# A change to a kernel

A Trainium2 kernel in raw Bass. Each change is traced through the code before it is run; then its result is given, and at the end why.

## The inputs

From the reference program:

~~~python
D_MODEL = 1024
BATCH = 1
SEQ = 512
DEPTH = 2
HEAD_DIM = 64
GROUP_HEADS = 4
GROUP_WIDTH = GROUP_HEADS * HEAD_DIM
N_GROUPS = 4
MIX_WIDTH = N_GROUPS * GROUP_WIDTH
BLOCK = 128
NEG_INF = -1e30
FOX_H = GROUP_HEADS
FOX_BIAS_INIT = 3.0
MLA_H = GROUP_HEADS
MLA_Q_RANK = D_MODEL // 4
MLA_KV_RANK = D_MODEL // 8
MLA_NOPE = HEAD_DIM
MLA_ROPE = HEAD_DIM // 2
MLA_V = HEAD_DIM
ROPE_THETA = 10000.0
SB_H = GROUP_HEADS
SWA_H = GROUP_HEADS
SWA_KV_H = 2
WINDOW = 128
D_FF = ((8 * D_MODEL + 767) // 768) * 256
ALPHA = (2.0 * DEPTH) ** 0.25
BETA = (8.0 * DEPTH) ** -0.25
SPLIT_SIZES = (
    FOX_H * HEAD_DIM, FOX_H * HEAD_DIM, FOX_H * HEAD_DIM, FOX_H,
    MLA_Q_RANK, MLA_KV_RANK, MLA_ROPE,
    SB_H * HEAD_DIM, SB_H * HEAD_DIM, SB_H * HEAD_DIM,
    SWA_H * HEAD_DIM, SWA_KV_H * HEAD_DIM, SWA_KV_H * HEAD_DIM,
)
IN_WIDTH = sum(SPLIT_SIZES)
MIX_WIDTH_2 = D_MODEL
DA_WIDTH = MIX_WIDTH_2 // 2
SC_WIDTH = MIX_WIDTH_2 // 4
DA_HEAD_DIM = 64
Q_BLOCK = 128
def setup_inputs(seed=0):
    out = dict(first_inputs(seed))
    for name, value in second_inputs(seed + 1).items():
        if name != "x":
            out[name + "_2"] = value
    return out
def setup_inputs(seed=0):
    import zlib
    import numpy as np
    out = dict(_drawn_inputs(seed))
    spreads = {}
    factors = {'fox_b_f': 26.392,
     'mla_g_q': 8.0,
     'mla_g_kv': 4.183,
     'swa_sinks': 3.68,
     'mix_g': 2.832,
     'ffn1_norm_2': 4.28,
     'lam_k1_2': 5.857,
     'lam_k2_2': 8.0,
     'subln_gain_2': 20.45,
     'lru_conv_b_2': 13.626,
     'lru_ba_2': 170.939,
     'lru_bx_2': 64.0,
     'ffn2_norm_2': 6.345,
     'final_norm_2': 21.102,
     'mix_norm_2': 3.077,
     'lru_wa_2': 3.109}
    for name, (base, spread) in spreads.items():
        noise = np.random.default_rng([zlib.crc32(name.encode()), seed]).standard_normal(out[name].shape)
        drawn = base * np.exp(spread * noise) if base else spread * noise
        out[name] = __import__('jax').numpy.asarray(drawn.astype(out[name].dtype))
    for name, factor in factors.items():
        out[name] = (out[name] * factor).astype(out[name].dtype)
    return out
~~~

## The kernel

This version passes the check below. Parts that the changes do not touch are left out, as marked.

~~~python
from contextlib import ExitStack, contextmanager
import math
import numpy as np
import concourse.bass as bass
from concourse import mybir
F32 = mybir.dt.float32
F32R = mybir.dt.float32r
ALU = mybir.AluOpType
ACT = mybir.ActivationFunctionType
AX = mybir.AxisListType
P = 128
D = 1024
# ... lines 13 to 15 left out
DC = D // P
TT = S // P
# ... lines 18 to 20 left out
ALPHA = (2.0 * DEPTH) ** 0.25
# ... lines 22 to 24 left out
UNIT = 8 * P
# ... lines 26 to 31 left out
C1 = dict(mix_g=0, ln1_g=8, ln1_b=16, ln2_g=24, ln2_b=32, g_q=40, g_kv=42, b_f=43, sink=44)
N1 = 48
C2 = dict(ffn1=0, mix=8, ffn2=16, sc_w=24, lru_w=30, lru_b=38, ba=40, bx=42, lam=44, subln=46,
# ... lines 35 to 40 stand in the diff
        self.known = known or {}
# ... lines 42 to 64 left out
        for key in mine:
# ... lines 66 to 69 left out
    def done(self, key, n=1):
        assert key not in self.events, (self.name, key)
        self.total += n
        self.events[key] = [self.total, {}]
        self.open[-1].append(key)
        self.counts.found[self.name] = self.events
        return self.sem, n
# ... lines 77 to 85 left out
    def after(self, key):
        return self.sem, self.number(key)
    def before(self, key):
        return self.sem, self.number(key) - self.credit
    def carried(self, first, again):
        known = self.counts.known
        if not known:
            return self.sem, 1
        (start, _), (later, loops) = known[self.name][first], known[self.name][again]
        name, _, i = self.counts.loops[-1]
        each = loops[name][0]
        assert later == start + each, (self.name, first, again)
        return self.sem, start + i * each
# ... lines 99 to 104 left out
def build(nc, t, known):
    counts = Counts(known)
    loop = counts.loop
    with ExitStack() as ctx:
# ... lines 109 to 114 left out
        def signal(name, credit=0):
            s = Signal(counts, ctx.enter_context(nc.semaphore(name)), name, credit)
            counts.signals.append(s)
            return s
        resid = sb("resid", [P, DC, S])
# ... lines 120 to 126 left out
        ones = sb("ones", [P, P])
        zero = sb("zero", [P, 1])
        par1 = sb("par1", [P, N1])
        par2 = sb("par2", [P, N2 + 2])
        small = sb("small", [P, 128])
        cum = sb("cum", [4, S])
        scale_by = sb("scale_by", [P, S])
        diag = sb("diag", [P, 4 * TT, P])
        work = sb("work", [P, 4, S])
        xn_hi, xn_lo = overlay(("xn_hi", [P, DC, S], F32R), ("xn_lo", [P, DC, S], F32R))
        probs_t, probs, aug_q, aug_k = overlay(
            ("probs_t", [P, 2, TT, S], F32), ("probs", [P, 3, S], F32),
            ("aug_q", [P, 4, S], F32R), ("aug_k", [P, S], F32R))
        probs2_t, probs2 = overlay(("probs2_t", [P, 2, TT, S], F32), ("probs2", [P, 6, S], F32))
# ... lines 141 to 150 left out
        (mix2, da_k, da_v, sc_c, sc_x, sc_b, lru_x, lru_g, xr, gate_r, gate_i, lru_a, lru_w, t5) = overlay(
            ("mix2", [P, DC, S], F32), ("da_k", [P, 4, S], F32), ("da_v", [P, TT, S], F32),
            ("sc_c", [P, 2, S], F32), ("sc_x", [P, 2, S], F32), ("sc_b", [P, 2, S], F32),
            ("lru_x", [P, 2, S], F32), ("lru_g", [P, 2, S], F32), ("xr", [P, 2, S], F32),
            ("gate_r", [P, 2, S], F32), ("gate_i", [P, 2, S], F32), ("lru_a", [P, 2, S], F32),
            ("lru_w", [P, 4, P], F32), ("t5", [P, 8, 256], F32))
        _, mix_hi, mix_lo = overlay(("mix2_again", [P, DC, S], F32), ("mix_hi", [P, DC, S], F32R),
                                    ("mix_lo", [P, DC, S], F32R))
# ... lines 159 to 164 left out
        bank_s = [ctx.enter_context(nc.psum_tensor(f"bank_s{i}", [P, S], F32)) for i in range(4)]
        stat_bank = bank_s[3]
# ... lines 167 to 180 left out
        sums = signal("sums")
        scores_ready = signal("scores_ready")
        turned = signal("turned")
        a_read = signal("a_read", 2)
        s_read = signal("s_read", 4)
        x_hi = signal("x_hi")
        squared = signal("squared")
# ... lines 188 to 191 left out
        v_read = signal("v_read", 2)
        x_lo = signal("x_lo")
        value = signal("value")
        centered = signal("centered")
        scaled = signal("scaled")
# ... lines 197 to 202 stand in the diff
        @block.sync
# ... lines 204 to 231 left out
        def _(pe):
            def a_bank(key):
                pe.wait_ge(*a_read.before(key))
                return bank_a[a_read.slot(key, 2)]
# ... lines 236 to 258 left out
            def is_split(tag):
                return lambda c: x_lo.after((tag, c))
            def project_rows(tag, n_units, cols):
                per = DC // n_units
                banks = [a_bank((tag, 0)), v_bank((tag, 1)), a_bank((tag, 2)), v_bank((tag, 3))]
                for n in range(n_units):
                    u = unit((tag, "unit", n))
                    for tile in range(TT):
                        cut = slice(tile * P, (tile + 1) * P)
                        for k in range(per):
                            c = n * per + k
                            mm = mm3(banks[tile][:, 0:cols], xn_hi[:, c, cut], xn_lo[:, c, cut],
                                     *w_tile(u, k, cols), c == 0, c == DC - 1)
# ... lines 272 to 306 stand in the diff
                    for f in range(FC):
                        i = c * FC + f
                        if i % 8 == 0:
                            u = unit((tag, "wd", i // 8))
                        if c == 0:
                            pe.wait_ge(*x_lo.after((tag, "h", f % 2)))
                        mm = mm3(b[:, :], *w_tile(u, i % 8), h_hi[:, f, :], h_lo[:, f, :], f == 0, f == FC - 1)
                        if i % 8 == 7:
# ... lines 315 to 331 stand in the diff
                with loop(pe, tag, FC // 2 - 1):
# ... lines 333 to 346 stand in the diff
                    if 2 <= n < len(items) + 2:
# ... lines 348 to 353 stand in the diff
                b = v_bank((tag, "out", h))
                for j in range(TT):
                    end = min((j + 2) * P, S) if banded else S
                    mm = pe.matmul(b[rows, j * P:end], v(j, h), pt[:, h % 2, j, j * P:end],
                                   start=(j == 0), stop=True, skip_group_check=True)
                mm.then_inc(*sums.done((tag, "out", h)))
            def half(n):
                return slice(n * HD, (n + 1) * HD)
            def fox():
                def scores(item):
# ... lines 364 to 369 left out
                    pe.matmul(b[:, i * P:n], ident_r[:, :], mask_r[:, :], start=False, stop=True,
                              skip_group_check=True).then_inc(*scores_ready.done(key))
                pe.wait_ge(*act_step.after("aug"))
# ... lines 373 to 378 stand in the diff
                    key = ("mla", h, i)
                    n, cut = (i + 1) * P, slice(i * P, (i + 1) * P)
                    b = s_bank(key)
                    pe.matmul(b[:, 0:n], mla_q[0:96, h, cut], mla_k[0:96, h, 0:n], start=True, stop=True)
# ... lines 383 to 389 stand in the diff
                    key = ("swa", h, i)
                    lo, n, cut, r = max(i - 1, 0) * P, (i + 1) * P, slice(i * P, (i + 1) * P), half(h // 2)
# ... lines 392 to 395 left out
                    pe.matmul(b[:, 0:n - lo], ident_r[:, :], alibi[:, h, 256 - (n - lo):256],
# ... lines 397 to 403 stand in the diff
                    key = ("stick", h, i)
                    n, r = (i + 1) * P, half(h % 2)
                    b = s_bank(key)
                    pe.matmul(b[:, 0:n], qmix[r, 4 + h // 2, i * P:n], sb_k[r, h // 2, 0:n], start=True, stop=True)
# ... lines 408 to 414 stand in the diff
                    n, cut = (i + 1) * P, slice(i * P, (i + 1) * P)
                    lo = max(i - 1, 0) * P
                    for m in range(2):
# ... lines 418 to 420 left out
                        pe.matmul(b[:, lo:n], ident[:, :], t5[:, 2 * h + m, 256 - (n - lo):256],
                                  start=False, stop=True, skip_group_check=True
# ... lines 423 to 429 stand in the diff
            pe.wait_ge(*dve_step.after("rel_rows"))
# ... lines 431 to 434 left out
            with loop(pe, "layer1", DEPTH):
                project("kr", v_bank, lambda c: x_lo.carried(("in1", c), ("ln2", c)))
                for n in range(3):
# ... lines 438 to 446 stand in the diff
                project_rows("fv", 2, 256)
# ... lines 448 to 480 left out
                for n, tiles in enumerate(UV_TILES):
# ... lines 482 to 486 left out
                    mm.then_inc(*(sums.done(("uv", n)) if n < 2 else w_used.done("ukv")))
                fox()
# ... lines 489 to 514 stand in the diff
                    project(("lx", n), v_bank)
# ... lines 516 to 536 left out
                for n in range(2):
                    unit(("pad", n))
                    pe.matmul(stat_bank[:, 2:4], ones[:, :], ones[:, 0:2], start=True, stop=True
# ... lines 540 to 553 stand in the diff
            def a_bank(key):
# ... lines 555 to 564 stand in the diff
                               ).then_inc(*rooted.done(tag))
# ... lines 566 to 590 stand in the diff
                    if c < DC:
# ... lines 592 to 598 left out
            def ffn(tag):
                def hidden(k, at, gate, up, h):
                    act.wait_ge(*w_used.after((tag, gate, k)))
                    act.activation(work[:, k, :], a_bank((tag, gate, k))[:, :], ACT.Silu
                                   ).then_inc(*a_read.done((tag, gate, k)))
                    act.wait_ge(*v_read.after((tag, up, k)))
                    act.activation(h_hi[:, at, :], work[:, 2 + k:3 + k, :], ACT.Copy
                                   ).then_inc(*x_hi.done((tag, h, k)))
                for k in range(2):
                    hidden(k, slice(k, k + 1), "gate0", "up0", "h0")
                with loop(act, tag, FC // 2 - 1) as i:
                    for k in range(2):
                        hidden(k, bass.ds(i * 2 + (2 + k), 1), "gate", "up", "h")
# ... lines 612 to 631 left out
            def keep_turned(tag, n, pt, blocks):
# ... lines 633 to 638 left out
                act.activation(pt[:, h % 2, lo:i + 1, i * P:(i + 1) * P],
# ... lines 640 to 651 stand in the diff
                               ("bucket_of", bucket_of[0:BUCKETS + 1, :])):
# ... lines 653 to 668 left out
            with loop(act, "layer1", DEPTH) as l:
# ... lines 670 to 672 left out
                act.dma_start(mla_v[:, :, :], t["alibi"]).then_inc(*par_in.done("tables1", 16))
# ... lines 674 to 680 stand in the diff
                act.activation(alibi[:, :, :], mla_v[:, :, :], ACT.Copy).then_inc(*act_step.done("alibi_r"))
# ... lines 682 to 708 left out
                for n, tiles in enumerate(UV_TILES):
                    k = len(tiles)
                    act.wait_ge(*(sums.after(("uv", n)) if n < 2 else w_used.after("ukv")))
                    act.activation(mla_v[:, tiles[0]:tiles[0] + k, :],
                                   a_bank(("uv", n))[:, 0:k * 256].rearrange("p (t c) -> p t c", t=k),
                                   ACT.Copy).then_inc(*a_read.done(("uv", n)))
# ... lines 715 to 721 stand in the diff
                        key, w = ("stick", *heads[n]), (heads[n][1] + 1) * P
# ... lines 723 to 725 left out
                        if n >= 2:
                            act.wait_ge(*dve_step.after(("stick", *heads[n - 2], "products")))
# ... lines 728 to 737 stand in the diff
# ... lines 738 to 741 left out
            with loop(act, "layer2", DEPTH) as l:
# ... lines 743 to 780 left out
                for n in range(len(heads) + 2):
                    if n < len(heads):
                        h, i = heads[n]
                        for m in range(2):
# ... lines 785 to 792 stand in the diff
                gained("rms3", C2["ffn2"], lambda c: act.wait_ge(*v_read.after(("wout", c))))
# ... lines 794 to 800 left out
        def _(dve):
            def v_bank(key):
                return bank_v[v_read.slot(key, 2)]
            def step(ins, key):
                ins.then_inc(*dve_step.done(key))
                dve.wait_ge(*dve_step.after(key))
# ... lines 807 to 810 left out
            def diagonals(tag, groups, column):
                for g in range(groups):
                    for tile in range(TT):
                        j = g * TT + tile
# ... lines 815 to 831 stand in the diff
                        g, last = c // per, c % per == per - 1
                        if c % per == 0:
                            dve.wait_ge(*sums.after((tag, "spread", g)))
                        if c >= 4:
                            dve.wait_ge(*x_lo.after((tag, c - 4)))
                        dve.scalar_tensor_tensor(out=work[:, c % 4, :], in0=source(c), scalar=par(c), in1=bank_s[g][:, :],
                                                 op0=ALU.mult, op1=ALU.mult
# ... lines 839 to 846 stand in the diff
                dve.wait_ge(*x_hi.after((tag, c)))
# ... lines 848 to 864 stand in the diff
                        dve.tensor_tensor(resid[:, c, :], resid[:, c, :], bank_s[0][:, :], ALU.mult
# ... lines 866 to 868 left out
            def ffn(tag):
                def hidden(k, at, gate, up, h):
                    dve.wait_ge(*a_read.after((tag, gate, k)))
                    dve.wait_ge(*w_used.after((tag, up, k)))
                    dve.tensor_tensor(work[:, 2 + k, :], work[:, k, :], v_bank((tag, up, k))[:, :], ALU.mult
                                      ).then_inc(*v_read.done((tag, up, k)))
                    hidden_lo(tag, k, at, h)
                for k in range(2):
                    hidden(k, slice(k, k + 1), "gate0", "up0", "h0")
                with loop(dve, tag, FC // 2 - 1) as i:
                    for k in range(2):
                        hidden(k, bass.ds(i * 2 + (2 + k), 1), "gate", "up", "h")
# ... lines 881 to 900 left out
            def down(tag, first, second, swap, after_chunk=None):
                for c in range(DC):
                    key = (tag, "down", c)
                    end = c * FC + FC - 1
                    dve.wait_ge(*(w_used.after((tag, "wd", end // 8)) if end % 8 == 7 else sums.after(key)))
                    b = v_bank(key)
                    if swap:
                        ins = dve.scalar_tensor_tensor(out=resid[:, c, :], in0=b[:, :], scalar=second,
                                                       in1=resid[:, c, :], op0=ALU.mult, op1=ALU.add)
                    else:
                        ins = dve.scalar_tensor_tensor(out=resid[:, c, :], in0=resid[:, c, :], scalar=first,
                                                       in1=b[:, :], op0=ALU.mult, op1=ALU.add)
                    ins.then_inc(*v_read.done(key))
                    if after_chunk:
                        after_chunk(c)
            def keep(key, ready, out, rows=slice(0, P), n=S):
                dve.wait_ge(*ready.after(key))
                dve.tensor_copy(out, v_bank(key)[rows, 0:n]).then_inc(*v_read.done(key))
# ... lines 919 to 925 stand in the diff
# ... lines 926 to 939 left out
                    if n >= 4 and heads[n - 4][1] == TT - 1:
# ... lines 941 to 946 stand in the diff
# ... lines 947 to 956 left out
            with loop(dve, "layer1", DEPTH):
# ... lines 958 to 966 left out
                dve.wait_ge(*v_read.after("kr"))
# ... lines 968 to 973 stand in the diff
                                  ).then_inc(*dve_step.done(("lat", "var")))
# ... lines 975 to 1023 left out
                for h in range(4):
                    r = slice(h * ROPE, (h + 1) * ROPE)
                    ins = dve.tensor_tensor(work[64:96, h, :], b[r, :], rope[r, 1, :], ALU.mult)
                ins.then_inc(*v_read.done(("uq", 4)))
                dve.wait_ge(*v_read.after(("uq", 4)))
                for h in range(4):
                    dve.tensor_tensor(mla_q[64:96, h, :], mla_q[64:96, h, :], work[64:96, h, :], ALU.add
# ... lines 1031 to 1037 stand in the diff
                        key, w, k = ("stick", h, i), (i + 1) * P, (n - 1) % 2
# ... lines 1039 to 1044 left out
                                          ).then_inc(*probs_ready.done(key))
# ... lines 1046 to 1061 stand in the diff
                gained_lo("first", C2["ffn1"], c)
            with loop(dve, "layer2", DEPTH):
                ffn_scaled("ffn1", "rms1")
                down("ffn1", 1.0, 0.5, True, lambda c: gained_lo("rms2", C2["mix"], c))
                for m, (q, k) in enumerate((("lq1", "lk1"), ("lq2", "lk2"))):
                    ins = dve.tensor_tensor(small[0:HD, 64 + m:65 + m], par2[0:HD, C2[q]:C2[q] + 1],
# ... lines 1068 to 1118 left out
                step(dve.tensor_scalar(small[:, 127:128], col(par2, C2, "subln"), par2[:, N2 + 1:N2 + 2], None, ALU.mult),
                     "subln")
# ... lines 1121 to 1145 left out
                for n in range(len(heads) + 4):
# ... lines 1147 to 1153 left out
                    if 1 <= n <= len(heads):
# ... lines 1155 to 1162 left out
                        dve.scalar_tensor_tensor(out=probs2[:, slot, 0:w], in0=probs2[:, slot + 1, 0:w],
                                                 scalar=small[:, 97 + k:98 + k], in1=probs2[:, slot, 0:w],
                                                 op0=ALU.mult, op1=ALU.add).then_inc(*probs_ready.done(("diff", h, i)))
# ... lines 1166 to 1172 stand in the diff
                    dve.wait_ge(*w_used.after(("wout", c)))
# ... lines 1174 to 1181 left out
                dve.scalar_tensor_tensor(out=resid[:, c, :], in0=resid[:, c, :], scalar=col(par2, C2, "final", c),
                                         in1=scale_by[:, :], op0=ALU.mult, op1=ALU.mult).then_inc(*scaled.done(("final", c)))
# ... lines 1184 to 1189 left out
    per = UNIT // w.shape[1]
# ... lines 1191 to 1196 left out
    tiles = down.reshape(FC, P, DC, P).transpose(1, 2, 0, 3).reshape(P, FC, UNIT)
# ... lines 1198 to 1206 left out
        cut = dict(zip("fq fk fv fg cq ckv kr sq sk sv wq wk wv".split(), np.split(
            w, np.cumsum([256, 256, 256, 4, 256, 128, 32, 256, 256, 256, 256, 128]), axis=1)))
        first = np.zeros((D, P), np.float32)
# ... lines 1210 to 1226 left out
        wo = a["w_o"][l].copy()
# ... lines 1228 to 1241 left out
    par1 = np.zeros((DEPTH, P, N1), np.float32)
# ... lines 1243 to 1248 left out
        mix_g = a["mix_g"][l].copy()
# ... lines 1250 to 1257 left out
        for name, source in (("ffn1", "ffn1_norm_2"), ("mix", "mix_norm_2"), ("ffn2", "ffn2_norm_2"),
                             ("lru_b", "lru_conv_b_2"), ("lam", "lru_lambda_2"), ("subln", "subln_gain_2")):
# ... lines 1260 to 1277 left out
    at = np.arange(P)
    f32 = np.float32
    causal = np.where(at[None, :] <= at[:, None], 0.0, NEG).astype(f32)
# ... lines 1281 to 1301 left out
    par1, par2, lru_w = _parameters(a)
# ... lines 1303 to 1325 left out
~~~

## The check

Each version is built for the chip and then run in the instruction-level simulator with its race detector on. The run must end, and the outputs must be finite and agree with the reference within bounds. A version can fail by a data race, a semaphore race, a deadlock, NaN or inf, wrong values, a read of memory that it has not written, or a refusal by the build. The simulator fills memory that was never written with NaN and refuses most reads of bytes that still belong to an earlier tile.

## Change 1, to the kernel above

~~~diff
--- before.py
+++ after.py
@@ -35,6 +35,7 @@
           final=47, lq1=55, lk1=56, lq2=57, lk2=58)
 N2 = 59
 UV_TILES = ((0, 1), (2,), (3,))
+GROUPS = ("fox", "mla", "stick", "swa")
 T5W = 3 * P
 class Counts:
     def __init__(self, known):
@@ -197,6 +198,7 @@
         diag_ready = signal("diag_ready")
         row_max = signal("row_max")
         probs_ready = signal("probs_ready")
+        added = signal("added")
         product = signal("product")
         dve_step = signal("dve_step")
         block = ctx.enter_context(nc.Block())
@@ -272,35 +274,32 @@
                         if n == n_units - 1 and tile < TT - 1:
                             mm.then_inc(*sums.done((tag, tile)))
                     mm.then_inc(*w_used.done((tag, "unit", n)))
-            def token_sums(key, tiles, n, first, last):
+            def token_sums(key, source, n=0, bank=stat_bank):
                 for tile in range(TT):
-                    mm = pe.matmul(stat_bank[:, n + tile:n + tile + 1], tiles(slice(tile * P, (tile + 1) * P)),
-                                   ones[:, 0:1], start=first and tile == 0, stop=True,
-                                   skip_group_check=True)
+                    mm = pe.matmul(bank[:, n + tile:n + tile + 1], source[:, tile * P:(tile + 1) * P],
+                                   ones[:, 0:1], start=True, stop=True, skip_group_check=True)
                 mm.then_inc(*sums.done(key))
             def spread(tag, groups=1):
                 for g in range(groups):
                     pe.wait_ge(*diag_ready.after((tag, g)))
-                    for tile in range(TT):
-                        mm = pe.matmul(bank_s[g][:, tile * P:(tile + 1) * P], ones[:, :],
-                                       diag[:, g * TT + tile, :], start=True, stop=True)
-                    mm.then_inc(*sums.done((tag, "spread", g)))
-            def square_sums(tag, c, per, n, wait=None):
-                pe.wait_ge(*(wait or squared.after((tag, c))))
-                token_sums((tag, "sum", c), lambda cut: work[:, c % 4, cut], c // per * TT, c == 0, c == n - 1)
-            def rms(tag, groups, per):
-                n = groups * per
-                for c in range(n):
-                    square_sums(tag, c, per, n)
-                spread(tag, groups)
-            def mean_chunk(tag, c):
-                pe.matmul(bank_s[0][:, :], ones[:, :], resid[:, c, :], start=c == 0, stop=True,
-                          skip_group_check=True).then_inc(*sums.done((tag, "mean", c)))
+                    pe.matmul(bank_s[g][:, :], ones[:, :], diag[:, g * TT:(g + 1) * TT, :], start=True, stop=True
+                              ).then_inc(*sums.done((tag, "spread", g)))
+            def square_sums(tag, wait=None):
+                pe.wait_ge(*(wait or added.after((tag, DC - 1))))
+                token_sums((tag, "sum"), work[:, 2, :])
+            def early_sums(tag, ready, source):
+                pe.wait_ge(*ready)
+                token_sums((tag, "sum"), source, 0, a_bank(tag))
+            def mean(tag):
+                pe.wait_ge(*added.after((tag, DC - 1)))
+                pe.matmul(bank_s[0][:, :], ones[:, :], work[:, 3, :], start=True, stop=True
+                          ).then_inc(*sums.done((tag, "mean")))
             def variance(tag):
-                for c in range(DC):
-                    square_sums(tag, c, DC, DC)
+                for c in range(0, DC, 2):
+                    pe.wait_ge(*added.after((tag, "pair", c)))
+                    token_sums((tag, "pair", c), work[:, c % 4, :], c // 2 * TT)
                 spread(tag)
-            def down(tag, after_chunk=None):
+            def down(tag):
                 for c in range(DC):
                     key = (tag, "down", c)
                     b = v_bank(key)
@@ -315,17 +314,11 @@
                             mm.then_inc(*w_used.done((tag, "wd", i // 8)))
                         elif f == FC - 1:
                             mm.then_inc(*sums.done(key))
-                    if after_chunk and c:
-                        pe.wait_ge(*v_read.after((tag, "down", c - 1)))
-                        after_chunk(c - 1)
-                if after_chunk:
-                    pe.wait_ge(*v_read.after((tag, "down", DC - 1)))
-                    after_chunk(DC - 1)
-            def ffn(tag, split, after_chunk=None, stats=None):
+            def ffn(tag, split, stats=None):
                 for k in range(2):
                     project((tag, "gate0", k), a_bank, None if k else split)
                     if stats and k == 0:
-                        square_sums(stats[0], DC - 1, DC, DC, stats[1])
+                        square_sums(*stats)
                     project((tag, "up0", k), v_bank)
                     if stats and k == 0:
                         spread(stats[0])
@@ -333,14 +326,14 @@
                     for k in range(2):
                         project((tag, "gate", k), a_bank)
                         project((tag, "up", k), v_bank)
-                down(tag, after_chunk)
+                down(tag)
             def turn(key, source, n):
                 pe.wait_ge(*probs_ready.after(key))
                 b = a_bank(key)
                 for j in range(n):
                     mm = pe.transpose(b[:, j * P:(j + 1) * P], source[:, j * P:(j + 1) * P], ident[:, :])
                 mm.then_inc(*turned.done(key))
-            def attend(items, scores, turn_item, finish):
+            def attend(items, scores, turn_item, finish, extra=None):
                 for n in range(len(items) + 3):
                     if n < len(items):
                         scores(items[n])
@@ -348,6 +341,8 @@
                         turn_item(n - 2)
                     if n >= 3 and items[n - 3][1] == TT - 1:
                         finish(items[n - 3][0])
+                    if extra:
+                        extra(n)
             heads = [(h, i) for h in range(4) for i in range(TT)]
             def values(tag, h, v, pt, rows, banded=False):
                 pe.wait_ge(*a_read.after((tag, h, TT - 1)))
@@ -373,6 +368,13 @@
                 pe.wait_ge(*dve_step.after("aug"))
                 attend(heads, scores, lambda n: turn(("fox", *heads[n]), probs[:, n % 3, :], heads[n][1] + 1),
                        lambda h: values("fox", h, lambda j, h: fox_v[:, j, half(h)], probs_t, half(h % 2)))
+            def group_sums(tag, n):
+                if n == 6:
+                    early_sums(tag, added.after((tag, "squares")), cq[:, 0, :])
+            def head_sums(n):
+                h = n // 4 - 2
+                if n % 4 == 1 and h in (0, 1):
+                    early_sums(("subln", h), squared.after(("subln", h)), work[:, h, :])
             def mla():
                 def scores(item):
                     h, i = item
@@ -383,7 +385,8 @@
                     pe.matmul(b[:, i * P:n], ident_r[:, :], mask_r[:, :], start=False, stop=True,
                               skip_group_check=True).then_inc(*scores_ready.done(key))
                 attend(heads, scores, lambda n: turn(("mla", *heads[n]), probs[:, n % 3, :], heads[n][1] + 1),
-                       lambda h: values("mla", h, lambda j, h: mla_v[:, j, half(h)], probs_t, half(h % 2)))
+                       lambda h: values("mla", h, lambda j, h: mla_v[:, j, half(h)], probs_t, half(h % 2)),
+                       lambda n: group_sums("fox", n))
             def swa():
                 def scores(item):
                     h, i = item
@@ -397,7 +400,8 @@
                               start=False, stop=True, skip_group_check=True).then_inc(*scores_ready.done(key))
                 attend(heads, scores, lambda n: turn(("swa", *heads[n]), probs[:, n % 3, :], min(heads[n][1], 1) + 1),
                        lambda h: values("swa", h, lambda j, h: swa_v[:, j, half(h // 2)], probs_t,
-                                        half(h // 2), banded=True))
+                                        half(h // 2), banded=True),
+                       lambda n: group_sums("stick", n))
             def stick():
                 def scores(item):
                     h, i = item
@@ -408,7 +412,8 @@
                     pe.matmul(b[:, i * P:n], ident_r[:, :], strict_r[:, :], start=False, stop=True,
                               skip_group_check=True).then_inc(*scores_ready.done(key))
                 attend(heads, scores, lambda n: turn(("stick", *heads[n]), probs[:, n % 3, :], heads[n][1] + 1),
-                       lambda h: values("stick", h, lambda j, h: sb_v[:, j, half(h)], probs_t, half(h % 2)))
+                       lambda h: values("stick", h, lambda j, h: sb_v[:, j, half(h)], probs_t, half(h % 2)),
+                       lambda n: group_sums("mla", n))
             def diff():
                 def scores(item):
                     h, i = item
@@ -423,7 +428,8 @@
                                   ).then_inc(*scores_ready.done(key))
                 attend(heads, scores,
                        lambda n: turn(("diff", *heads[n]), probs2[:, n % 3 * 2, :], heads[n][1] + 1),
-                       lambda h: values("diff", h, lambda j, h: da_v[:, j, h * P:(h + 1) * P], probs2_t, slice(0, P)))
+                       lambda h: values("diff", h, lambda j, h: da_v[:, j, h * P:(h + 1) * P], probs2_t, slice(0, P)),
+                       lambda n: head_sums(n))
             pe.sem_inc(w_used.sem, SLOTS)
             pe.wait_ge(*fills.after("ones"))
             pe.wait_ge(*rel_in.after("bucket_of"))
@@ -438,9 +444,10 @@
                     project(("c", n), a_bank)
                 for n in range(2):
                     project(("fq", n), a_bank)
-                for n, at in enumerate((0, 0, TT)):
-                    pe.wait_ge(*squared.after(("lat", n)))
-                    token_sums(("lat", "sum", n), lambda cut: mla_q[:, n, cut], at, n == 0, n == 2)
+                pe.wait_ge(*added.after(("lat", "pair")))
+                token_sums(("lat", "sum", 0), mla_q[:, 0, :])
+                pe.wait_ge(*squared.after(("lat", 2)))
+                token_sums(("lat", "sum", 2), mla_q[:, 2, :], TT)
                 for n in range(2):
                     project(("fk", n), v_bank)
                 spread("lat", 2)
@@ -489,26 +496,20 @@
                 mla()
                 stick()
                 swa()
-                rms("mixnorm", 4, 2)
+                early_sums("swa", added.after(("swa", "squares")), cq[:, 0, :])
+                spread("mixnorm", 4)
                 for c in range(DC):
                     project(("wo", c), v_bank, is_split("mixnorm") if c == 0 else None)
-                    if c:
-                        pe.wait_ge(*v_read.after(("wo", c - 1)))
-                        mean_chunk("ln1", c - 1)
-                pe.wait_ge(*v_read.after(("wo", DC - 1)))
-                mean_chunk("ln1", DC - 1)
+                mean("ln1")
                 variance("ln1")
-                ffn("ffn", is_split("ln1"), lambda c: mean_chunk("ln2", c))
+                ffn("ffn", is_split("ln1"))
+                mean("ln2")
                 variance("ln2")
-            def all_but_last(tag):
-                return lambda c: square_sums(tag, c, DC, DC) if c < DC - 1 else None
-            for c in range(DC - 1):
-                square_sums("first", c, DC, DC)
             with loop(pe, "layer2", DEPTH):
-                ffn("ffn1", lambda c: x_lo.carried(("first", c), ("next", c)), all_but_last("rms2"),
-                    ("rms1", squared.carried(("first", DC - 1), ("next", DC - 1))))
+                ffn("ffn1", lambda c: x_lo.carried(("first", c), ("next", c)),
+                    ("rms1", added.carried(("first", DC - 1), ("next", DC - 1))))
                 project(("lg", 0), a_bank, is_split("rms2"))
-                square_sums("rms2", DC - 1, DC, DC)
+                square_sums("rms2")
                 project(("lg", 1), a_bank)
                 spread("rms2")
                 for n in range(2):
@@ -540,14 +541,14 @@
                               ).then_inc(*w_used.done(("pad", n)))
                 pe.wait_ge(*dve_step.after(("q2", 3)))
                 diff()
-                rms("subln", 4, 1)
+                for h in (2, 3):
+                    pe.wait_ge(*squared.after(("subln", h)))
+                    token_sums((("subln", h), "sum"), work[:, h, :], h * TT)
+                spread("subln", 4)
                 for c in range(DC):
                     project(("wout", c), v_bank, is_split("subln") if c == 0 else None, mix_hi, mix_lo)
-                    if c:
-                        square_sums("rms3", c - 1, DC, DC)
-                ffn("ffn2", is_split("rms3"), all_but_last("next"),
-                    ("rms3", squared.after(("rms3", DC - 1))))
-            square_sums("final", DC - 1, DC, DC, squared.after(("next", DC - 1)))
+                ffn("ffn2", is_split("rms3"), ("rms3", None))
+            square_sums("final", added.after(("next", DC - 1)))
             spread("final")
         @block.scalar
         def _(act):
@@ -555,10 +556,8 @@
                 return bank_a[a_read.slot(key, 2)]
             def split_hi(tag, c, source, dest=xn_hi):
                 act.activation(dest[:, c, :], source, ACT.Copy).then_inc(*x_hi.done((tag, c)))
-            def square(tag, c, source):
-                if c >= 4:
-                    act.wait_ge(*sums.after((tag, "sum", c - 4)))
-                act.activation(work[:, c % 4, :], source, ACT.Square).then_inc(*squared.done((tag, c)))
+            def square(key, source, out):
+                act.activation(out, source, ACT.Square).then_inc(*squared.done(key))
             def root(tag, groups):
                 act.wait_ge(*dve_step.after((tag, "var")))
                 act.activation(small[:, 16:16 + groups * TT], small[:, 0:groups * TT], ACT.Sqrt
@@ -566,25 +565,35 @@
             def copy_bank(key, ready, out, rows=slice(0, P), n=S, func=ACT.Copy, **kw):
                 act.wait_ge(*ready.after(key))
                 act.activation(out, a_bank(key)[rows, 0:n], func, **kw).then_inc(*a_read.done(key))
-            def rms(tag, groups, per, source, ready, dest=xn_hi):
-                for c in range(groups * per):
-                    ready(c)
-                    square(tag, c, source(c))
-                root(tag, groups)
+            def apply_norm(tag, groups, per, dest):
                 for c in range(groups * per):
                     last = c % per == per - 1
                     act.wait_ge(*(scaled if last else value).after((tag, c)))
                     split_hi(tag, c, work[:, c % 4, :], dest)
+            def early_squares(tag, n, source):
+                if n == 4:
+                    act.wait_ge(*v_read.after((tag, "out", 3)))
+                    for c in range(2):
+                        square((tag, c), source[:, c, :], cq[:, c, :])
+                if n == 6:
+                    keep_sums(tag, GROUPS.index(tag))
+            def keep_sums(key, g):
+                act.wait_ge(*sums.after((key, "sum")))
+                act.activation(small[:, g * TT:(g + 1) * TT], a_bank(key)[:, 0:TT], ACT.Copy).then_inc(*a_read.done(key))
             def gained(tag, column, ready):
                 for c in range(DC):
                     ready(c)
                     act.activation(xn_hi[:, c, :], resid[:, c, :], ACT.Copy, scale=par2[:, column + c:column + c + 1]
                                    ).then_inc(*x_hi.done((tag, c)))
-                    square(tag, c, resid[:, c, :])
+                    if c >= 2:
+                        act.wait_ge(*added.after((tag, max(c - 2, 1))))
+                    square((tag, c), resid[:, c, :], work[:, c % 2, :])
             def norm_ln(tag, columns, split):
                 for c in range(DC):
                     act.wait_ge(*centered.after((tag, c)))
-                    square(tag, c, resid[:, c, :])
+                    if c >= 4:
+                        act.wait_ge(*sums.after((tag, "pair", c // 2 * 2 - 4)))
+                    square((tag, c), resid[:, c, :], work[:, c % 4, :])
                 root(tag, 1)
                 g, b = (C1[x] for x in columns)
                 for c in range(DC + 1):
@@ -640,12 +649,14 @@
                                a_bank(key)[:, 0:blocks * P].rearrange("p (j q) -> p j q", q=P), ACT.Copy
                                ).then_inc(*a_read.done(key))
             heads = [(h, i) for h in range(4) for i in range(TT)]
-            def softmax(tag, width, blocks):
+            def softmax(tag, width, blocks, before=None, source=None):
                 for n in range(len(heads) + 2):
                     if n < len(heads):
                         exp_item((tag, *heads[n]), probs[:, n % 3, :], width(heads[n][1]), n)
                     if n >= 2:
                         keep_turned(tag, n - 2, probs_t, blocks(heads[n - 2][1]))
+                    if before:
+                        early_squares(before, n, source)
             act.sem_inc(a_read.sem, 2)
             act.sem_inc(s_read.sem, 4)
             for name, dest in (("rel", rel[0:BUCKETS, :]), ("rel_far", rel_far[0:BUCKETS, :]),
@@ -674,7 +685,7 @@
                 for n in range(3):
                     copy_bank(("c", n), w_used, cq[:, n, :])
                     act.wait_ge(*a_read.after(("c", n)))
-                    act.activation(mla_q[:, n, :], cq[:, n, :], ACT.Square).then_inc(*squared.done(("lat", n)))
+                    square(("lat", n), cq[:, n, :], mla_q[:, n, :])
                 for n in range(2):
                     copy_bank(("fq", n), w_used, qmix[:, n, :], scale=HD ** -0.5)
                 act.wait_ge(*par_in.after("tables1"))
@@ -715,7 +726,7 @@
                 causal = lambda i: (i + 1) * P
                 softmax("fox", causal, lambda i: i + 1)
                 act.wait_ge(*sums.after(("fox", "out", 3)))
-                softmax("mla", causal, lambda i: i + 1)
+                softmax("mla", causal, lambda i: i + 1, "fox", qmix[:, 0:2, :])
                 act.wait_ge(*sums.after(("mla", "out", 3)))
                 for n in range(len(heads) + 2):
                     if n < len(heads):
@@ -728,10 +739,14 @@
                         act.activation(work[:, n % 2, 0:w], b[:, 0:w], ACT.Sigmoid, scale=-1.0).then_inc(*s_read.done(key))
                     if n >= 2:
                         keep_turned("stick", n - 2, probs_t, heads[n - 2][1] + 1)
+                    early_squares("mla", n, qmix[:, 2:4, :])
                 act.wait_ge(*sums.after(("stick", "out", 3)))
-                softmax("swa", lambda i: min(i + 1, 2) * P + 1, lambda i: min(i, 1) + 1)
-                rms("mixnorm", 4, 2, lambda c: qmix[:, c, :],
-                    lambda c: act.wait_ge(*v_read.after(("swa", "out", 3))))
+                softmax("swa", lambda i: min(i + 1, 2) * P + 1, lambda i: min(i, 1) + 1, "stick", qmix[:, 4:6, :])
+                act.wait_ge(*a_read.after("stick"))
+                early_squares("swa", 4, qmix[:, 6:8, :])
+                keep_sums("swa", 3)
+                root("mixnorm", 4)
+                apply_norm("mixnorm", 4, 2, xn_hi)
                 norm_ln("ln1", ("ln1_g", "ln1_b"), True)
                 ffn("ffn")
                 norm_ln("ln2", ("ln2_g", "ln2_b"), True)
@@ -785,8 +800,17 @@
                             exp_item(("diff", h, i, m), probs2[:, n % 3 * 2 + m, :], (i + 1) * P, 2 * (n % 8) + m)
                     if n >= 2:
                         keep_turned("diff", n - 2, probs2_t, heads[n - 2][1] + 1)
-                rms("subln", 4, 1, lambda c: mix2[:, c, :], lambda c: act.wait_ge(*v_read.after(("diff", "out", c))),
-                    mix_hi)
+                    h = n // 4 - 2
+                    if h in (0, 1) and n % 4 == 0:
+                        act.wait_ge(*v_read.after(("diff", "out", h)))
+                        square(("subln", h), mix2[:, h, :], work[:, h, :])
+                    if h in (0, 1) and n % 4 == 1:
+                        keep_sums(("subln", h), h)
+                for h in (2, 3):
+                    act.wait_ge(*v_read.after(("diff", "out", h)))
+                    square(("subln", h), mix2[:, h, :], work[:, h, :])
+                root("subln", 4)
+                apply_norm("subln", 4, 1, mix_hi)
                 for c in range(4, DC):
                     act.wait_ge(*dve_step.after(("mix2", c)))
                     split_hi("subln", c, mix2[:, c, :], mix_hi)
@@ -815,17 +839,17 @@
                         ins = dve.tensor_scalar(diag[:, j, :], ident[:, :], small[:, column + j:column + j + 1],
                                                 None, ALU.mult)
                     ins.then_inc(*diag_ready.done((tag, g)))
-            def inverse_root(tag, groups, last, n, eps):
-                dve.wait_ge(*sums.after((tag, "sum", last)))
-                dve.tensor_scalar(small[:, 0:groups * TT], stat_bank[:, 0:groups * TT], 1.0 / n, eps,
+            def inverse_root(tag, groups, n, eps, source=stat_bank):
+                dve.tensor_scalar(small[:, 0:groups * TT], source[:, 0:groups * TT], 1.0 / n, eps,
                                   ALU.mult, ALU.add).then_inc(*dve_step.done((tag, "var")))
                 inverse(tag, groups)
+            def add_pair(key, a, b):
+                dve.tensor_tensor(a, a, b, ALU.add).then_inc(*added.done(key))
             def inverse(tag, groups):
                 dve.wait_ge(*rooted.after(tag))
                 step(dve.reciprocal(small[:, 0:groups * TT], small[:, 16:16 + groups * TT]), (tag, "rstd"))
                 diagonals(tag, groups, 0)
-            def rms(tag, groups, per, source, par, n, eps, hi=xn_hi, lo=xn_lo):
-                inverse_root(tag, groups, groups * per - 1, n, eps)
+            def apply_norm(tag, groups, per, source, par, hi, lo):
                 total = groups * per
                 for c in range(total + 1):
                     if c < total:
@@ -839,8 +863,18 @@
                                                  ).then_inc(*(scaled if last else value).done((tag, c)))
                     if c:
                         split_lo(tag, c - 1, work[:, (c - 1) % 4, :], hi, lo)
+            def accumulate(tag, c, out, chunk, ready=None):
+                if c:
+                    if ready:
+                        dve.wait_ge(*ready)
+                    if c > 1:
+                        dve.wait_ge(*added.after((tag, c - 1)))
+                    dve.tensor_tensor(out, chunk(0) if c == 1 else out, chunk(c), ALU.add).then_inc(*added.done((tag, c)))
+            def sum_squares(tag, c):
+                accumulate(tag, c, work[:, 2, :], lambda c: work[:, c % 2, :], squared.after((tag, c)))
             def factor(tag):
-                inverse_root(tag, 1, DC - 1, D, 1e-6)
+                dve.wait_ge(*sums.after((tag, "sum")))
+                inverse_root(tag, 1, D, 1e-6)
                 dve.wait_ge(*sums.after((tag, "spread", 0)))
                 step(dve.tensor_copy(scale_by[:, :], bank_s[0][:, :]), (tag, "factor"))
             def gained_lo(tag, column, c):
@@ -848,17 +882,28 @@
                 dve.scalar_tensor_tensor(out=xn_lo[:, c, :], in0=resid[:, c, :], scalar=par2[:, column + c:column + c + 1],
                                          in1=xn_hi[:, c, :].bitcast(F32), op0=ALU.mult, op1=ALU.subtract
                                          ).then_inc(*x_lo.done((tag, c)))
+                sum_squares(tag, c)
             def times_factor(out, signalled, ready, source=None):
                 dve.wait_ge(*ready)
                 dve.tensor_tensor(out, out if source is None else source, scale_by[:, :], ALU.mult).then_inc(*signalled)
             def col(par, table, name, c=0):
                 return par[:, table[name] + c:table[name] + c + 1]
+            def sum_chunks(tag, c, ready):
+                accumulate(tag, c, work[:, 3, :], lambda c: resid[:, c, :], ready)
             def norm_ln(tag, split):
-                dve.wait_ge(*sums.after((tag, "mean", DC - 1)))
-                for c in range(DC):
-                    dve.scalar_tensor_tensor(out=resid[:, c, :], in0=bank_s[0][:, :], scalar=-1.0 / D, in1=resid[:, c, :],
-                                             op0=ALU.mult, op1=ALU.add).then_inc(*centered.done((tag, c)))
-                inverse_root(tag, 1, DC - 1, D, 1e-5)
+                dve.wait_ge(*sums.after((tag, "mean")))
+                for c in range(DC + 2):
+                    if c < DC:
+                        dve.scalar_tensor_tensor(out=resid[:, c, :], in0=bank_s[0][:, :], scalar=-1.0 / D,
+                                                 in1=resid[:, c, :], op0=ALU.mult, op1=ALU.add
+                                                 ).then_inc(*centered.done((tag, c)))
+                    if c >= 2 and c % 2:
+                        dve.wait_ge(*squared.after((tag, c - 2)))
+                        add_pair((tag, "pair", c - 3), work[:, (c - 3) % 4, :], work[:, (c - 2) % 4, :])
+                dve.wait_ge(*sums.after((tag, "pair", DC - 2)))
+                step(dve.tensor_reduce(small[:, 16:16 + TT], stat_bank[:, 0:4 * TT].rearrange("p (g t) -> p t g", t=TT),
+                                       AX.X, ALU.add), (tag, "sum"))
+                inverse_root(tag, 1, D, 1e-5, small[:, 16:16 + TT])
                 dve.wait_ge(*sums.after((tag, "spread", 0)))
                 for c in range(DC + 2):
                     if c < DC:
@@ -919,7 +964,7 @@
             heads = [(h, i) for h in range(4) for i in range(TT)]
             def half(n):
                 return slice(n * HD, (n + 1) * HD)
-            def softmax(tag, width, out):
+            def softmax(tag, width, out, before=None):
                 for n in range(len(heads) + 4):
                     if n < len(heads):
                         h, i = heads[n]
@@ -941,6 +986,11 @@
                         h = heads[n - 4][0]
                         rows, dest = out(h)
                         keep((tag, "out", h), sums, dest, rows)
+                    if before and n == 5:
+                        early_add(before)
+            def early_add(tag):
+                dve.wait_ge(*squared.after((tag, 1)))
+                add_pair((tag, "squares"), cq[:, 0, :], cq[:, 1, :])
             dve.sem_inc(v_read.sem, 2)
             dve.wait_ge(*fills.after("ones"))
             dve.wait_ge(*rel_in.after("bucket_of"))
@@ -968,6 +1018,8 @@
                 for h in range(4):
                     dve.tensor_tensor(mla_k[64:96, h, :], work[64:96, 2, :], work[64:96, 3, :], ALU.add
                                       ).then_inc(*dve_step.done(("kr", h)))
+                dve.wait_ge(*squared.after(("lat", 1)))
+                add_pair(("lat", "pair"), mla_q[:, 0, :], mla_q[:, 1, :])
                 dve.wait_ge(*sums.after(("lat", "sum", 2)))
                 dve.tensor_scalar(small[:, 0:TT], stat_bank[:, 0:TT], 1.0 / 256, 1e-6, ALU.mult, ALU.add)
                 dve.tensor_scalar(small[:, TT:2 * TT], stat_bank[:, TT:2 * TT], 1.0 / P, 1e-6, ALU.mult, ALU.add
@@ -1031,7 +1083,7 @@
                                       ).then_inc(*dve_step.done(("mla_q", h)))
                 causal = lambda i: (i + 1) * P
                 softmax("fox", causal, lambda h: (half(h % 2), qmix[half(h % 2), h // 2, :]))
-                softmax("mla", causal, lambda h: (half(h % 2), qmix[half(h % 2), 2 + h // 2, :]))
+                softmax("mla", causal, lambda h: (half(h % 2), qmix[half(h % 2), 2 + h // 2, :]), "fox")
                 for n in range(1, len(heads) + 4):
                     if n <= len(heads):
                         h, i = heads[n - 1]
@@ -1046,16 +1098,23 @@
                     if n >= 4 and heads[n - 4][1] == TT - 1:
                         h = heads[n - 4][0]
                         keep(("stick", "out", h), sums, qmix[half(h % 2), 4 + h // 2, :], half(h % 2))
-                softmax("swa", lambda i: min(i + 1, 2) * P + 1, lambda h: (half(h // 2), qmix[half(h // 2), 6 + h % 2, :]))
-                rms("mixnorm", 4, 2, lambda c: qmix[:, c, :], lambda c: col(par1, C1, "mix_g", c), 256, 1e-6)
+                    if n == 5:
+                        early_add("mla")
+                softmax("swa", lambda i: min(i + 1, 2) * P + 1, lambda h: (half(h // 2), qmix[half(h // 2), 6 + h % 2, :]),
+                        "stick")
+                early_add("swa")
+                dve.wait_ge(*a_read.after("swa"))
+                inverse_root("mixnorm", 4, 256, 1e-6, small)
+                apply_norm("mixnorm", 4, 2, lambda c: qmix[:, c, :], lambda c: col(par1, C1, "mix_g", c), xn_hi, xn_lo)
                 for c in range(DC):
                     dve.wait_ge(*w_used.after(("wo", c)))
                     dve.scalar_tensor_tensor(out=resid[:, c, :], in0=resid[:, c, :], scalar=ALPHA,
                                              in1=v_bank(("wo", c))[:, :], op0=ALU.mult, op1=ALU.add
                                              ).then_inc(*v_read.done(("wo", c)))
+                    sum_chunks("ln1", c, v_read.after(("wo", c)))
                 norm_ln("ln1", True)
                 ffn("ffn")
-                down("ffn", ALPHA, 1.0, False)
+                down("ffn", ALPHA, 1.0, False, lambda c: sum_chunks("ln2", c, v_read.after(("ffn", "down", c))))
                 norm_ln("ln2", True)
             dve.wait_ge(*par_in.after("par2"))
             for c in range(DC):
@@ -1166,7 +1225,11 @@
                     if n >= 4 and heads[n - 4][1] == TT - 1:
                         h = heads[n - 4][0]
                         keep(("diff", "out", h), sums, mix2[:, h, :])
-                rms("subln", 4, 1, lambda c: mix2[:, c, :], lambda c: small[:, 127:128], P, 1e-5, mix_hi, mix_lo)
+                dve.wait_ge(*a_read.after(("subln", 1)))
+                dve.wait_ge(*sums.after((("subln", 3), "sum")))
+                step(dve.tensor_copy(small[:, 2 * TT:4 * TT], stat_bank[:, 2 * TT:4 * TT]), ("subln", "sums"))
+                inverse_root("subln", 4, P, 1e-5, small)
+                apply_norm("subln", 4, 1, lambda c: mix2[:, c, :], lambda c: small[:, 127:128], mix_hi, mix_lo)
                 for c in range(4, DC):
                     split_lo("subln", c, mix2[:, c, :], mix_hi, mix_lo)
                 for c in range(DC):
~~~

### Trace

1. Hunks in order.
- `GROUPS` and signal `added` are new.
- PE: `token_sums` writes four columns with `start=True` each; `spread` becomes one 512-column matmul per group; `square_sums`, `early_sums` (for the groups), `mean` and `variance` read presummed buffers (`work[:, 2]`, `cq[:, 0]`, `work[:, 3]`, `work[:, 0/2]`).
- PE `down` and `ffn` lose `after_chunk`. `attend` gains `extra`; `group_sums` and `head_sums` take a `bank_a` slot.
- PE "lat": sums come from a pair. The layer code is rewired.
- ACT: `square` takes an output; `early_squares`, `keep_sums` (to `small[:, g*4:]`) and `apply_norm` are new; `gained` uses `work[:, c%2]`; `norm_ln` waits for pair sums.
- DVE: `add_pair`, `accumulate`, `sum_squares`, `sum_chunks` and `early_add` are new; `norm_ln` reduces `stat_bank[:, 0:16]`; mixnorm and subln take their sums from `small`.

2. `token_sums` with repeated `start=True`. Does the second column's start destroy the first? The Trainium skill's PSUM page says a `first_mm` clears bits over the bank, not data, and nothing here accumulates across columns any more. Columns 0..3 keep their values. The old `spread` also started four times in one bank and read them all. Closed.

3. `spread`: the output is `bank_s[g][:, :]`, 512 fp32 = 2048 bytes, one bank; moving is `diag[:, g*TT:(g+1)*TT, :]`, 4×128 = 512 contiguous columns, within the 128×512 limit. The operand is [P,4,P] against a 2-D output. The element counts agree; whether the builder wants equal rank is not printed, so a small doubt stays.

4. `early_sums` in the `bank_a` rotation for "fox". PE trip n=6 of `mla` does scores(6), turn(4), values of head 0, then `early_sums`; trip 7 turns item 5. ACT trip 6 does exp 6, `keep_turned` 4, then `keep_sums("fox", 0)`; trip 7 keeps item 5. Both orders give item 4, "fox", item 5, so slot parity and `a_read` numbers agree. Stick: ACT trip 6 keeps item 4 and then "mla"; PE trip 6 is the same. Swa is the same with "stick". "swa" itself comes after the loop on both sides. Closed.

5. Can these waits form a cycle? ACT trip 4 waits `v_read.after(("fox","out",3))`, which DVE did at trip 19 of its fox softmax, before mla. DVE trip 5 waits `squared.after(("fox", 1))`, made by ACT trip 4, whose `keep_turned(2)` needs PE trip 4 only. PE trip 6 then waits `added`, from DVE trip 5. Each wait points to an earlier trip. DVE's stick loop starts at 1, and its trip 5 serves item 4, whose sigmoid ACT issues before its squares in trip 4. No cycle.

6. Reuse of `cq`. ACT writes `cq[:, 0:2]` for "mla" only after `keep_sums("fox")` waited on `sums`, which follows PE's read, which follows DVE's add. So the chain orders all three. First use: the latents were consumed by projections preceding fox on PE, and fox out 3 lies behind that. `cq`'s dtype and aliases are in left-out lines.

7. `small[:, 0:16]` now lives through mla, stick and swa. Groups write 0:4, 4:8, 8:12, 12:16; DVE waits `a_read.after("swa")` and scales in place. Most softmax columns are left out; of them 97+k is printed, and 64+m and 127 are printed for other uses. An overlap cannot be shown.

8. "lat": DVE adds `mla_q[:, 1]` into `mla_q[:, 0]` after `squared` ("lat",1); PE waits `added` and then `squared` ("lat",2), writing columns 0:4 and 4:8. DVE reaches the add after "kr", projected earlier on PE. DVE then waits sum 2, which PE issues after sum 0, and the tensor engine page says matmuls complete in order. Closed.

9. `gained` and `sum_squares`. c=0 writes slot 0, c=1 slot 1. c=2 and c=3 wait `added` 1, which read both slots. c=4 waits `added` 2 (slot 0), c=7 waits `added` 5 (slot 1). DVE c=1 writes `work[:, 2]` = slots 0+1 after `squared` 1; c=2 waits `added` 1, and so on to 7. `accumulate` makes nothing at c=0, and no wait names ("x", 0).

10. After it: in the next ffn1, ACT overwrites `work[:, 0]` and `work[:, 1]`. Slot 0 was last read by DVE's add c=6, which precedes the `x_lo` of c=7 on the strict-FIFO DVE queue; gate0 waits for that `x_lo`. Slot 1 was read by c=7; PE waits `added` 7 in `square_sums` before projecting ("gate0", 1). DVE's `factor` waits for the sum before any new `work[:, 2]`. Ordered.

11. `added.carried(("first", 7), ("next", 7))` asserts later == start + each. ("first", 7) is the last `added` before the loop, and ("next", c) comes from the closing `gained_lo` calls of the layer, so ("next", 7) should be the last in the body. The difference is then one full trip. The `squared` version it replaces needed the same position.

12. `norm_ln`. DVE trips 3, 5, 7, 9 add pairs 0, 2, 4, 6 after `squared` 1, 3, 5, 7; slots 0+1, 2+3, 0+1, 2+3. PE reads `work[:, c % 4]`: 0, 2, 0, 2, into columns 0, 4, 8, 12. ACT c=4 and 5 wait pair 0's sum, c=6 and 7 pair 2's. ACT c=3 overwrites `work[:, 3]`, the mean's operand, but `centered` follows DVE's wait on ("mean"). The reduce views `(g t)` as `t g` and sums four partials; `step` orders `small[:, 16:20]` before its read, and ACT's root overwrites those columns only after "var". Positional argument order of `tensor_reduce` has no printed precedent.

13. `sum_chunks`: c=1 reads resid 0 and 1 after waiting `v_read` of chunk 1; later chunks wait `v_read` and `added`. Is `work[:, 3]` free? For ln1, `split_lo` waited `x_hi` of mixnorm's last chunk; for ln2, `hidden_lo` waited `x_hi` of the last h. Free. The mean matmul overwrites `bank_s[0]` after `added` 7, behind DVE's last read of it.

14. subln. DVE keeps out 0 at trip 7 and out 1 at 11; ACT squares at 8 and 12 into `work[:, 0]`, `work[:, 1]`; PE sums at 9 and 13 after turn(7) and turn(11); ACT keeps at 9 and 13 after `keep_turned` 7 and 11. Rotation agrees. Heads 2 and 3 are squared after every exp, so writing `stat_bank` = `bank_s[3]` cannot meet a score read. DVE waits `a_read` ("subln",1) and sum 3, copies columns 8:16, and normalises. `spread` into `bank_s[3]` follows `diag_ready`, behind that copy.

15. Removed waits: `apply_norm` on DVE reads `qmix` and `mix2` that DVE kept; ACT's squares waited on those `v_read`s and DVE waits on their results, so the reads are ordered. "pad" rewrites `stat_bank[:, 2:4]` only after `spread("rms2")`, which follows DVE's read.

16. No fault is found. The riskiest access is ACT overwriting `work[:, 0:2]` in ffn1 after `sum_squares`, closed by `pe.wait_ge(*(wait or added.after((tag, DC - 1))))` and the `x_lo` wait. Residual doubt lies in unseen `small` columns, `cq`'s declaration and operand-rank rules. Forecast: it passes.

Verdict before the run: it passes the check (chance of passing: 82 in 100).

### Result

The version passed the check.

## Why change 1 passed

A near version deadlocked:

~~~text
DeadlockException: Deadlock detected!
simulate(): machine quiescent with 26 timeline(s) still parked — deadlock:
  Core 0: DVE waits for PE, PE waits for ACT, ACT waits for DVE.
  The program has branches, so an instruction said to be still to come may never run.
  Core 0: DVE is stuck at I-9067 (TensorReduce, kernel.py:974): scores_ready (Sem122) is 
~~~

From that version to this one:

~~~diff
--- before.py
+++ after.py
@@ -576,5 +576,5 @@
                     for c in range(2):
                         square((tag, c), source[:, c, :], cq[:, c, :])
-                if n == 8:
+                if n == 6:
                     keep_sums(tag, GROUPS.index(tag))
             def keep_sums(key, g):
@@ -805,5 +805,5 @@
                         act.wait_ge(*v_read.after(("diff", "out", h)))
                         square(("subln", h), mix2[:, h, :], work[:, h, :])
-                    if h in (0, 1) and n % 4 == 3:
+                    if h in (0, 1) and n % 4 == 1:
                         keep_sums(("subln", h), h)
                 for h in (2, 3):
~~~

The tightest place is the extra `bank_a` slot that PE claims in `early_sums`. `a_bank` waits on `a_read.before(key)`, with a credit of 2, and `a_read` is numbered in the order in which ACT calls `done`. So a claim waits for ACT's release two numbers earlier, whose slot PE must already have filled; claiming slots in ACT's release order ensures that; this rule comes from the code.

In `mla`, PE trip 6 turns item 4 and then claims "fox"; trip 7 turns item 5. With `if n == 6:`, ACT releases item 4, "fox", item 5, the same order.

With `if n == 8:`, ACT releases item 4, item 5, item 6, then "fox". PE's claim of "fox" at trip 6 then needs two uses back, item 5, already read, but PE turns item 5 only at trip 7. PE waits for ACT. ACT at trip 7 needs item 7's maximum, DVE needs item 7's scores, and PE has not reached them. That is the ring in the message, with DVE stuck on `scores_ready` in a TensorReduce; the trips are likely, since the message names no item.

The subln line has the same mismatch. With `n % 4 == 3` ACT keeps at 11, after items 8 and 9, while PE claims at 9, before turning item 8. It would likely block too; that line alone was not run.

On a chip. No chip run of this version is shown, and a pass in the simulator leaves that open.

The trace in hindsight. The forecast was right. Step 4 decided it: it matched PE's and ACT's order "item 4, "fox", item 5"; step 14 did the same for subln at 9 and 13.

Step 5 is false in "Each wait points to an earlier trip": its own ACT trip 4 waits on PE trip 4, and ACT trip 6 on PE trip 6, the same trip. The absence of a cycle rests on order within the trip.

The pass settles the operand rank in step 3, the `tensor_reduce` arguments in step 12, and the `small` columns and `cq` in steps 6 and 7. Those two steps rested on left-out lines, as did step 11 on the closing `gained_lo` calls.

To carry over. When a new user joins a rotating bank whose slots are numbered by the reader's releases, write out the claim order of the producer and the release order of the reader around the inserted trip and check that they are identical.
